# A change to a kernel

A Trainium2 kernel in raw Bass. Each change is traced through the code before it is run; then its result is given, and at the end why.

## The inputs

From the reference program:

~~~python
D_MODEL = 2048
BATCH = 1
SEQ = 256
DEPTH = 1
HG_HEADS = 8
HG_KDIM = 128
HG_VDIM = 128
HG_QF = HG_HEADS * HG_KDIM
HG_WIDTH = HG_HEADS * HG_VDIM
HG_CHUNK = 64
AT_HEADS = 16
AT_KV_HEADS = 2
AT_HEAD_DIM = 64
AT_GROUP = AT_HEADS // AT_KV_HEADS
AT_WIDTH = AT_HEADS * AT_HEAD_DIM
AT_KV_WIDTH = AT_KV_HEADS * AT_HEAD_DIM
WINDOW = 128
BLOCK = 128
D_FF = 4 * D_MODEL
EPS = 1e-6
SPLIT_SIZES = (HG_QF, HG_QF, HG_WIDTH, HG_WIDTH, AT_WIDTH, AT_KV_WIDTH, AT_KV_WIDTH, D_MODEL, D_MODEL)
D_IN = sum(SPLIT_SIZES)
N_DIFF_HEADS = 8
DIFF_QK_DIM = 64
DIFF_V_DIM = 2 * DIFF_QK_DIM
N_DSA_HEADS = 8
DSA_HEAD_DIM = 128
N_IDX_HEADS = 16
IDX_DIM = 64
INDEX_TOPK = 256
D_FF_2 = ((8 * D_MODEL // 3 + 255) // 256) * 256
ROPE_THETA = 500000.0
ROPE_FRACTION = 4
Q_BLOCK = 128
ADA_CHUNKS = 6
RMS_EPS = 1e-6
DIFF_Q = N_DIFF_HEADS * 2 * DIFF_QK_DIM
DIFF_K = N_DIFF_HEADS * 2 * DIFF_QK_DIM
DIFF_V = N_DIFF_HEADS * DIFF_V_DIM
DSA_Q = N_DSA_HEADS * DSA_HEAD_DIM
IDX_K = IDX_DIM
def setup_inputs(seed=0):
    out = dict(first_inputs(seed))
    for name, value in second_inputs(seed + 1).items():
        if name != "x":
            out[name + "_2"] = value
    return out
def setup_inputs(seed=0):
    import zlib
    import numpy as np
    out = dict(_drawn_inputs(seed))
    spreads = {}
    factors = {'q_norm': 3.48,
     'k_norm': 3.366,
     'sinks': 6.792,
     'g_attn_pre_2': 3.259,
     'g_attn_post_2': 4.676,
     'g_ffn_pre_2': 3.479,
     'g_ffn_post_2': 4.841,
     'lambda_q1_2': 64.0,
     'lambda_k1_2': 200.0,
     'lambda_q2_2': 4.103,
     'g_diff_sub_2': 5.543}
    for name, (base, spread) in spreads.items():
        noise = np.random.default_rng([zlib.crc32(name.encode()), seed]).standard_normal(out[name].shape)
        drawn = base * np.exp(spread * noise) if base else spread * noise
        out[name] = __import__('jax').numpy.asarray(drawn.astype(out[name].dtype))
    for name, factor in factors.items():
        out[name] = (out[name] * factor).astype(out[name].dtype)
    return out
~~~

## The kernel

This version passes the check below. Parts that the changes do not touch are left out, as marked.

~~~python
from contextlib import ExitStack
import numpy as np
import concourse.bass as bass
from concourse import mybir
F32 = mybir.dt.float32
F32R = mybir.dt.float32r
I32 = mybir.dt.int32
ACT = mybir.ActivationFunctionType
ALU = mybir.AluOpType
AX = mybir.AxisListType
P = 128
T = 256
D = 2048
ND = D // P
# ... lines 15 to 22 left out
Z_DQ, Z_DK, Z_DV, Z_SQ, Z_SK, Z_SV, Z_IQ, Z_IKW, Z_IK, Z_FF2 = 0, 8, 16, 24, 32, 33, 34, 42, 43, 32
C_NMIX, C_NFFN, C_GAPRE, C_GAPOST, C_GFPRE, C_GFPOST, C_C, C_LB, C_HG, C_GD, C_QN, C_KN = (
# ... lines 25 to 28 left out
class Layer:
    def __init__(self, before, steps, wide=None):
        self.panel = before.panel + sum(before.steps) if before else 0
        self.step = before.step + before.wide if before else 0
        self.steps = steps
        self.wide = len(steps) if wide is None else wide
L1 = Layer(None, [4] * 11, wide=9)
LG = Layer(L1, [4] * 8, wide=0)
# ... lines 37 to 44 stand in the diff
LF2 = Layer(L8B, ([4] * 12) * 2 + [4] * 6 + [3] * 4, wide=0)
N_PANELS = LF2.panel + sum(LF2.steps)
N_HALVES = 2 * N_PANELS
# ... lines 48 to 52 left out
ADA_FOLDS_AT = [2 * L4.panel + 2, 2 * LF1.panel + 2]
for c in range(4):
    up = LF1.panel + 32 * c
# ... lines 56 to 71 left out
PANEL_INC = 64
N_VECTORS = 14
N_SMALL = 10
def build(nc, x, norm_mix, w_in, lb_logits, hg_norm, q_norm, k_norm, sinks, w_hg_out, w_at_out,
# ... lines 76 to 84 left out
    with ctx:
        base = 16512
        def at(name, shape, dt, kb):
            return nc.alloc_sbuf_tensor_at(name, shape, dt, offset=base + int(kb * 1024))
# ... lines 89 to 91 left out
        hs = at("hs", [P, ND, 2 * T], F32R, 64)
# ... lines 93 to 102 left out
        te = at("te", [P, 4, T], F32, 172)
# ... lines 104 to 107 left out
        mix_rows = at("mix_rows", [P, 2, D], F32, 124)
        f_rows = at("f_rows", [P, 2, D], F32, 124)
        ff_rows = at("ff_rows", [P, 2, D], F32, 156)
# ... lines 111 to 117 left out
        ident = at("ident", [P, P], F32, 199)
# ... lines 119 to 128 left out
        dup = at("dup", [P, 2, P], F32, 202.5)
# ... lines 130 to 166 left out
        iw = sm_cols[:, 224:256].rearrange("p (b n) -> p b n", b=2)
# ... lines 168 to 182 left out
        mixed_rows = at("mixed_rows", [P, 2, 2, 512], F32, 104)
        pt1 = at("pt1", [P, 4, 3 * P], F32, 112)
        vt1 = at("vt1", [P, 2, P], F32, 118)
# ... lines 186 to 191 stand in the diff
        posi = at("posi", [P, T], I32, 180)
        ang = at("ang", [P, T], F32, 181)
        rnd = at("rnd", [P, T], F32, 182)
        red = at("red", [P, T], F32, 183)
        ps = ctx.enter_context(nc.psum_tensor("ps", [P, 8, 512], F32))
        sems = {}
        def sem(name):
            if name not in sems:
                sems[name] = ctx.enter_context(nc.semaphore(name))
            return sems[name]
        raw_loaded = [sem(f"raw_loaded{i}") for i in range(RAW_SLOTS)]
        wh_ready, wl_ready, half_used = sem("wh_ready"), sem("wl_ready"), sem("half_used")
        tile_done, half_copied, tile_summed = sem("tile_done"), sem("half_copied"), sem("tile_summed")
        ada_loaded = [sem(f"ada_loaded{i}") for i in range(4)]
        across_done, across_copied, across_summed = sem("across_done"), sem("across_copied"), sem("across_summed")
# ... lines 207 to 214 left out
        G_HG, G_AT = 5376, 5376 + D
        @block.sync
        def _(sp):
            slots = raw[:].rearrange("p s (k n) -> p s k n", k=KT_PANEL)
            def load(p, slot, parts):
                sp.wait_ge(wl_ready, 2 * p + 2)
                for n, (c0, width, src) in enumerate(parts):
                    inc = 16 if n < len(parts) - 1 else PANEL_INC - 16 * n
                    sp.dma_start(slots[:, slot, :, c0:c0 + width], src).then_inc(raw_loaded[slot], inc)
# ... lines 224 to 226 left out
            def small(dst, src, signal=small_loaded):
                loads[signal] += 1
                sp.dma_start(dst, src).then_inc(signal, 16)
# ... lines 230 to 271 left out
            for s in range(8):
                c0 = (G_HG, G_AT)[s % 2] + 512 * (s // 2)
# ... lines 274 to 297 left out
            for s in range(11):
                for k in range(4):
                    w = ks(win2, k)
                    c0 = {0: 4352, 1: 4864}.get(s, (3072, 3584, 0, 512, 1024, 1536, 2048, 2560)[s - 3])
# ... lines 302 to 338 left out
        FILL_MIX, FILL_MIXED, FILL_FFN, FILL_A, FILL_ATT, FILL_F = range(6)
# ... lines 340 to 369 left out
        def bank(t, n):
            return 4 * (t % 2) + n
        @block.tensor
        def _(pe):
            def step(p, dp, t, dt, tiles, rhs, panels=4, split=None, after={}, done=0):
                pe.wait_ge(tile_summed, 4 * (t + dt) + 4)
                last = len(tiles) - 1
                for h in range(done, 2 * panels):
                    slot = (2 * p + h) % WH_SLOTS
                    if split is not None:
                        pe.wait_ge(split[0], split[1] + 2 * h + 2)
                    pe.wait_ge(wl_ready, 2 * (p + dp) + h + 9)
                    for n, (c0, m) in enumerate(tiles):
                        b = bank(t, n)
                        for kk in range(2):
                            k = 2 * h + kk
                            w0 = 512 * kk + c0
                            nc.tensor.matmul(ps[0:m, b, :], wh[:, slot, w0:w0 + m], rhs(n, k), start=k == 0, stop=False)
                        for kk in range(2):
                            k = 2 * h + kk
                            w0 = 512 * kk + c0
                            mm = nc.tensor.matmul(ps[0:m, b, 0:T], wl[:, slot, w0:w0 + m], rhs(n, k)[:, 0:T],
                                                  start=False, stop=k == 4 * panels - 1)
                        if h == 2 * panels - 1 and n < last:
                            mm.then_inc(tile_done, 1 if n < last - 1 else 4 - last)
                    mm.then_inc(half_used, 1)
                    if h in after:
                        after[h]()
            def first_half():
                pe.wait_ge(tile_summed, 4)
                pe.wait_ge(sem("hs_lo"), 2)
                pe.wait_ge(wh_ready, 1)
                for n, (c0, m) in enumerate(FULL):
                    for k in range(2):
                        nc.tensor.matmul(ps[:, n, :], wh[:, 0, 512 * k + c0:512 * k + c0 + m], hs[:, k, :],
                                         start=k == 0, stop=False)
                pe.wait_ge(wl_ready, 9)
                for n, (c0, m) in enumerate(FULL):
                    for k in range(2):
# ... lines 409 to 415 stand in the diff
                        pe.wait_ge(split[0], split[1] + 2 * h + 2)
# ... lines 417 to 427 stand in the diff
                    if i:
                        mm.then_inc(half_used, 1)
                    elif h == last:
                        mm.then_inc(done, 1)
                for h in range(last + 1 - apart):
                    weights(h)
                    tokens(h, 0)
                    tokens(h, 1)
                    if h in after:
                        after[h]()
                for i in range(2):
                    for h in range(last + 1 - apart, last + 1):
                        if i == 0:
                            weights(h)
                        tokens(h, i)
            FULL = [(0, P), (P, P), (2 * P, P), (3 * P, P)]
            def from_hs(n, k):
# ... lines 445 to 514 left out
            def factors_of_x():
                pe.wait_ge(sem("row_diagonal"), 2)
                pe.wait_ge(tile_summed, 12)
# ... lines 518 to 538 left out
            nc.tensor.transpose(ps[:, 3, 0:ND], rows2[0:ND, :], ident[0:ND, 0:ND]).then_inc(sem("vectors_turned"), 1)
# ... lines 540 to 542 left out
            step(0, 0, 0, 0, FULL, from_hs, split=(sem("hs_lo"), 0), done=1,
                 after=dict([(h, first_turn_after(2 + h)) for h in range(1, 5)] + [(5, last_turns)]))
# ... lines 545 to 552 left out
            for d in range(2):
                pe.wait_ge(tile_summed, 20 + 4 * d)
                across(16 + 4 * d, 4, 4 * d, normed_part)
            for s in range(6, 10):
                if s < 8:
                    pe.wait_ge(sem("v_ready"), 2 * s - 10)
                step(4 * s, 0, s - 2, 0, FULL, from_hs)
            def query_sums():
                pe.wait_ge(tile_summed, 4 * 9 + 4)
# ... lines 562 to 580 left out
            def hg_states(h):
# ... lines 582 to 585 left out
                else:
                    pe.wait_ge(sem("v_ready"), 4)
# ... lines 588 to 606 left out
            def keys_double():
# ... lines 608 to 612 left out
                mm.then_inc(sem("keys_doubled"), 1)
            def values_turn():
# ... lines 615 to 617 left out
                mm.then_inc(sem("v_turned"), 1)
# ... lines 619 to 638 left out
            def swa_mix(u):
                g, heads = unit_heads(u)
                pe.wait_ge(sem("v_ready"), 5)
                pe.wait_ge(SWA["pt_ready"], 2 * (u + 1))
                v = vt1[:, :, 64 * (g // 2):64 * (g // 2) + 64]
                for part in range(3):
                    for j, m in enumerate(heads):
                        dst = ps[half(m), 6, (0, P, P)[part]:(P, T, T)[part]]
# ... lines 647 to 650 left out
            def heads_of_first(n):
# ... lines 652 to 668 left out
                if n == 25:
                    pe.wait_ge(sem("v_ready"), 5)
# ... lines 671 to 681 left out
            for s in range(8):
                if s < 2:
                    pe.wait_ge(tile_summed, 4 * LY.step + 4 + 4 * s)
                else:
                    pe.wait_ge(sem("gate_copied"), 2 * s - 2)
                across(LG.panel + 4 * s, 4, (2, 0)[s % 2], normed_part,
                       after={h: heads_of_first_after(8 * s + h) for h in range(8)})
# ... lines 689 to 716 left out
            for d in range(4):
                if d in (0, 2):
                    pe.wait_ge(sem("hs_lo"), ND * FILL_MIXED + (12, 16)[d // 2])
                across(L4.panel + 4 * d, 4, (4, 6, 0, 2)[d], mixed_part,
                       split=(sem("hs_lo"), ND * FILL_MIXED) if d == 0 else None,
                       after={2: out_turn_after(d - 1) if d else mixed_turn_after(3)})
            def ffn_chunk(c):
                t = LF1.step + 4 * c
                for s in range(4):
# ... lines 726 to 731 left out
                    step(LF1.panel + 4 * s, 32 * c, t + s, 0, FULL, from_hs,
                         split=(sem("hs_lo"), ND * FILL_FFN) if (c, s) == (0, 0) else None,
                         after={1: out_turn_after(3), 4: factors_across} if (c, s) == (0, 0) else {})
                pe.wait_ge(tile_summed, 4 * (t + 4) + 4)
                for d in range(4):
                    if d == 2:
                        pe.wait_ge(tile_summed, 4 * (t + 4) + 8)
                    across(LF1.panel + 32 * c + 16 + 4 * d, 4, (4, 6, 0, 2)[d], ff_part,
                           split=(sem("ff_lo"), 16 * c) if d == 0 else None, apart=4 if (c, d) == (3, 3) else 0)
            for c in range(4):
# ... lines 742 to 760 stand in the diff
                    for qt in range(2):
                        for i in (4 * f + 2 * j, 4 * f + 2 * j + 1):
                            mm = nc.tensor.matmul(ps[:, 4 + i % 4, QT[qt]],
                                                  z[half(i), Z_IQ + i // 2, qt * P:(qt + 1) * P],
                                                  z[half(i), Z_IK, 0:KEYS[qt]], start=True, stop=True)
# ... lines 766 to 791 left out
            def dsa_mix(u):
                pe.wait_ge(DSA["pt_ready"], 2 * (u + 1))
                for j in range(2):
                    mix(ps[:, 6, j * T:(j + 1) * T], vts, pt1[:, 2 * (u % 2) + j, :]).then_inc(DSA["mixed"], 1)
# ... lines 796 to 804 left out
            def diff_turn(u):
# ... lines 806 to 810 left out
                for i in range(3):
                    mm = nc.tensor.transpose(ps[:, 6, i * P:(i + 1) * P], smw1[:, u % 4, 0, i * P:(i + 1) * P],
                                             ident[:])
# ... lines 814 to 820 stand in the diff
            def heads_of_second(n):
                if n == 25:
                    index_prepare()
# ... lines 824 to 845 left out
                    pe.wait_ge(sem("spread_loaded"), 3)
                    pair_spreads(PN_DIFF, (5, 6, 7, 4))
            pe.wait_ge(across_summed, 36)
# ... lines 849 to 859 stand in the diff
                    for n, (c0, m) in enumerate(FULL):
                        if h == 0 and i:
                            pe.wait_ge(sem("proj_copied"), 4 * i - 3 + n)
                        for kk in range(2):
                            k = 2 * h + kk
                            w0 = 512 * kk + c0
                            sums = ps[:, n, 0:T]
                            nc.tensor.matmul(sums, wh[:, slot, w0:w0 + m], hs[:, k, 0:T], start=k == 0, stop=False)
                            nc.tensor.matmul(sums, wl[:, slot, w0:w0 + m], hs[:, k, 0:T], start=False, stop=False)
                            mm = nc.tensor.matmul(sums, wh[:, slot, w0:w0 + m], hs[:, k, T:2 * T], start=False,
# ... lines 870 to 872 left out
                    mm.then_inc(half_used, 1)
# ... lines 874 to 876 left out
            def values_part(k, c0):
                return hs[:, k, c0:c0 + P]
            def dsa_part(k, c0):
                return hs[:, k, c0:c0 + P]
            def diff_part(k, c0):
                return hs[:, 8 + k, c0:c0 + P]
            def heads_after(n):
                return lambda: heads_of_second(n)
            for d in range(2):
                pe.wait_ge(sem("proj_copied"), 22 + 2 * d)
                across(L7V.panel + 4 * d, 4, 2 * d, values_part,
                       after={h: heads_after(72 + 8 * d + h) for h in range(8)})
# ... lines 889 to 895 stand in the diff
                       after={h: heads_after(88 + 4 * s + h) for h in range(4)})
            for s in range(4):
                if s < 2:
# ... lines 899 to 901 left out
                across(L8B.panel + 2 * s, 2, 2 * s, diff_part,
                       split=(sem("hs_lo"), ND * FILL_ATT + 8) if s == 0 else None, apart=4 if s == 3 else 0)
# ... lines 904 to 920 left out
            for c in range(3):
                up = LF2.panel + 48 * c
                steps, panels = (8, 4) if c < 2 else (6, 3)
                for s in range(steps):
# ... lines 925 to 934 left out
                    after = {h: turn_after(1, 3 + h) for h in range(5)} if g == 0 else {}
                    if s:
                        after = {2: hidden_turn_after(c, g - 1, 2 * s - 2)}
                    across(up + 4 * s, 4, 2 * (g % 2), normed_part,
                           split=(sem("hs_lo"), ND * FILL_F) if g == 0 else None, after=after, done=sem("gate_done"))
                last = 8 * c + steps - 1
                for d in range(4):
# ... lines 942 to 945 left out
                    across(up + 4 * steps + panels * d, panels, 2 * d, ff_part,
                           split=(ff2_lo, 16 * c) if d == 0 else None, apart=4 if (c, d) == (2, 3) else 0,
                           after={2: hidden_turn_after(c, last, 2 * steps - 2)} if d == 0 else {})
# ... lines 949 to 954 left out
        def _(act):
            def feed(h, dp):
# ... lines 957 to 963 left out
                act.wait_ge(half_used, h + 2 * dp + 1)
# ... lines 965 to 989 left out
            def copy_halves(t, dt, p_end, dp, widths=(P, P, P, P)):
                last = len(widths) - 1
                for n, m in enumerate(widths):
                    if n < last:
                        act.wait_ge(tile_done, 3 * (t + dt) + n + 1)
                    else:
                        act.wait_ge(half_used, 2 * (p_end + dp) + 4)
                    act.wait_ge(tile_summed, 4 * (t + dt) + n + 5)
                    nc.scalar.activation(te[0:m, n, :], ps[0:m, bank(t, n), T:2 * T], ACT.Copy
                                         ).then_inc(half_copied, 1 if n < 3 and n < last else 4 - n)
# ... lines 1000 to 1030 left out
            def hs_high(f, j):
                for k in (2 * j, 2 * j + 1):
                    act.wait_ge(sem("hs_value"), ND * f + k + 1)
                    nc.scalar.activation(hs[:, k, 0:T], ts[:, k % 4, :], ACT.Copy).then_inc(sem("hs_hi"), 1)
            def rows_out(a, p_end, b, dst, d):
                for r in range(2):
                    if r == 0:
                        act.wait_ge(across_done, a + 1)
                    else:
                        act.wait_ge(half_used, 2 * p_end + 4)
                    nc.scalar.activation(dst[:, r, 512 * d:512 * d + 512], ps[:, b + r, :], ACT.Copy
                                         ).then_inc(across_copied, 1)
            def pair_squares(ns):
                for n in ns:
                    if n >= 2:
                        act.wait_ge(sem("pair_summed"), n - 1)
                    t0 = pair_norms[n][0]
                    nc.scalar.activation(psq[:, n % 2, :, :], z[:, t0:t0 + 2, :], ACT.Square
                                         ).then_inc(sem("pair_squared"), 1)
            def pair_roots(ns, b):
# ... lines 1051 to 1053 left out
                nc.scalar.activation(rstd[0:64, 1, :], ps[0:64, b, 0:T], ACT.Sqrt, bias=eps[0:64, :],
                                     scale=1.0 / 64).then_inc(sem("set_rooted"), 1)
# ... lines 1056 to 1060 left out
            nc.scalar.activation(cols[:, 0:ND], ps[:, 3, 0:ND], ACT.Copy).then_inc(sem("cols_ready"), 1)
            def x_square(t):
# ... lines 1063 to 1066 left out
                if t:
                    act.wait_ge(sem("x_squared"), 2)
                    nc.scalar.activation(x_root, x_sum, ACT.Sqrt, bias=eps, scale=1.0 / D).then_inc(sem("x_rooted"), 1)
            def first_high(j):
                act.wait_ge(sem("xn_turned"), j + 1)
                for a in range(2):
                    k = 2 * j + a
                    nc.scalar.activation(hs[:, k, 0:T], ps[:, 4 + j % 4, a * T:(a + 1) * T], ACT.Copy,
                                         scale=cols[:, C_NMIX + k:C_NMIX + k + 1]).then_inc(sem("hs_hi"), 1)
# ... lines 1076 to 1122 left out
            def hg_values(d):
                for i in range(2):
# ... lines 1125 to 1128 left out
                    nc.scalar.activation(z[:, Z_HI + 4 * d:Z_HI + 4 * d + 4, i * P:(i + 1) * P],
                                         ps[:, 4 * d + i, :].rearrange("p (h c) -> p h c", h=4), ACT.Copy,
                                         scale=x_root[:, i:i + 1]).then_inc(sem("v_ready"), 1)
# ... lines 1132 to 1146 left out
            for s in range(6, 11):
                for h in range(8):
# ... lines 1149 to 1166 left out
                    if (s, h) == (10, 1):
                        act.wait_ge(tile_summed, 4 * 7 + 12)
# ... lines 1169 to 1179 left out
            def keys_out(t0, n, count, b):
                act.wait_ge(sem("keys_doubled"), count)
                nc.scalar.activation(z[:, t0:t0 + n, :], ps[:, b, 0:n * T].rearrange("p (a t) -> p a t", a=n),
                                     ACT.Copy).then_inc(sem("keys_ready"), 1)
            def hg_token(h):
# ... lines 1185 to 1187 left out
                nc.scalar.activation(tok[:, h % 2, :, :], ps[:, 4, 0:T].rearrange("p (a c) -> p a c", a=2),
                                     ACT.Copy).then_inc(sem("hg_tok"), 1)
# ... lines 1190 to 1207 left out
            def swa_high(u):
                act.wait_ge(sem("ohg_lo"), 8)
                act.wait_ge(SWA["mixed"], 2 * (u + 1))
                nc.scalar.activation(oat[:, u, 0:T], ps[:, 6, 0:T], ACT.Copy).then_inc(SWA["out_hi"], 1)
            def heads_of_first(n):
                if n % 2 == 0 and 0 <= (n - 2) // 2 < 8:
                    hg_token((n - 2) // 2)
                if n == 20:
                    keys_out(Z_AK, 2, 1, 4)
                    act.wait_ge(sem("keys_ready"), 1)
# ... lines 1218 to 1225 left out
                if n == 24:
                    act.wait_ge(sem("v_turned"), 1)
                    nc.scalar.activation(vt1[:], ps[:, 7, 0:2 * P].rearrange("p (a c) -> p a c", a=2), ACT.Copy
                                         ).then_inc(sem("v_ready"), 1)
                if n == 28:
                    for h in range(8):
                        act.wait_ge(sem("hg_gated"), h // 2 + 1)
                        nc.scalar.activation(ohg[:, h, 0:T], z[:, Z_HI + h, :], ACT.Copy).then_inc(sem("ohg_hi"), 1)
# ... lines 1234 to 1239 left out
            def gates_out(s):
                if s:
                    act.wait_ge(sem("gate_stored"), 16 * s)
                for i in range(2):
                    if i == 0:
                        act.wait_ge(across_done, s + 3)
                    else:
                        act.wait_ge(half_used, 2 * (LG.panel + 4 * s) + 12)
# ... lines 1248 to 1334 left out
            act.dma_start(mask[:], k_causal).then_inc(sem("masks_loaded"), 16)
            def rope_roll(r):
                t0, n, w = ropes[r]
# ... lines 1338 to 1347 stand in the diff
                    act.wait_ge(sem("rope_sin"), r - 3)
                rows = roll_rows(w)
                for i, (to, frm, count) in enumerate(rows):
                    act.dma_start(rolled[to:to + count, r % 4, 0:n, :], z[frm:frm + count, t0:t0 + n, :]
# ... lines 1352 to 1377 left out
            def diff_pt(u):
# ... lines 1379 to 1382 left out
                nc.scalar.activation(pt1[:, u % 2, :], ps[:, 6, 0:3 * P], ACT.Copy).then_inc(DIFF["pt_ready"], 1)
            def diff_high(u):
                act.wait_ge(DIFF["mixed"], u + 1)
                nc.scalar.activation(z[:, Z_DV + u, :], ps[:, 7, 0:T], ACT.Copy).then_inc(DIFF["out_hi"], 1)
            def attention_high(tiles):
                for j in tiles:
                    src = z[:, (Z_SQ if j < 8 else Z_DV - 8) + j, :]
# ... lines 1390 to 1401 stand in the diff
                    rope_roll(ROLL_AT[n])
                if 33 <= n < 49 and (n - 33) % 4 < 2:
                    first = (n - 33) // 4 * 4 + (n - 33) % 4 * 2
# ... lines 1405 to 1410 left out
                if n == 88:
                    act.wait_ge(sem("row_spilled"), 16)
                    act.wait_ge(sem("hs_lo"), ND * FILL_ATT + 8)
                    act.dma_start(ga_row[:], row_spill[0:1, :].to_broadcast([P, D])).then_inc(sem("row_loaded"), 16)
# ... lines 1415 to 1420 left out
                if 81 <= n < 85:
                    act.wait_ge(DSA["out_hi"], 4)
                    act.wait_ge(half_used, 2 * (L7V.panel + 4) + n - 81 + 5)
# ... lines 1424 to 1427 left out
                if n == 90:
                    act.wait_ge(sem("spread_in"), 48)
                    nc.scalar.activation(spread[:], spread_in2[:], ACT.Copy).then_inc(sem("spread_loaded"), 1)
# ... lines 1431 to 1443 left out
                if n == 98:
                    pair_roots(PN_DIFF, 4)
                if n == 100:
# ... lines 1447 to 1457 stand in the diff
                        act.wait_ge(sem("proj_done"), 3 * i + n + 1)
                    else:
                        act.wait_ge(half_used, 2 * (L7N.panel + 4 * i + 4) + 4)
                    nc.scalar.activation(z[:, narrow_tile(i, n), :], ps[:, n, 0:T], ACT.Copy
                                         ).then_inc(sem("proj_copied"), 1)
            for i in range(6):
                p = L7N.panel + 4 * i
                for h in range(8):
                    if h == 7:
                        narrow_out(i)
                    feed(2 * p + h + 4, 0)
                    heads_of_second(2 * (p - L7.panel) + h)
            def values_out(d):
# ... lines 1471 to 1477 stand in the diff
                                         ps[:, 2 * d + i, :].rearrange("p (h c) -> p h c", h=4), ACT.Copy
                                         ).then_inc(sem("v_ready"), 1)
            for d in range(2):
                p = L7V.panel + 4 * d
                for h in range(8):
# ... lines 1483 to 1485 left out
                    heads_of_second(2 * (p - L7.panel) + h)
            for s in range(4):
                p = L8A.panel + 2 * s
                for h in range(4):
                    feed(2 * p + h + 4, 0)
# ... lines 1491 to 1497 stand in the diff
                    feed(2 * p + h + 4, 0)
                    if s and h == 1:
                        row_squares(R_MIXED, mix_rows, s - 1, across_summed, 38 + 2 * s)
            last = 8 * R_MIXED
            row_squares(R_MIXED, mix_rows, 2, across_summed, 44)
            row_square(last + 6, R_MIXED, mix_rows, 3, 0, across_summed, 47)
            row_roots(R_MIXED, 4, FIRST)
            feed(2 * LF2.panel, 0)
# ... lines 1506 to 1523 left out
            def gated(p, g, u):
# ... lines 1525 to 1530 left out
                for i in range(2):
                    if i == 0:
                        act.wait_ge(sem("gate_done"), g + 1)
                    else:
                        act.wait_ge(half_used, 2 * p + 12)
# ... lines 1536 to 1539 left out
            for c in range(2):
                for s in range(8):
                    gated(LF2.panel + 48 * c + 4 * s, 8 * c + s, 2 * s)
                for d in range(4):
                    p = LF2.panel + 48 * c + 32 + 4 * d
                    for h in range(8):
# ... lines 1546 to 1550 left out
                            act.dma_start(row_spill[1].rearrange("(j p) -> p j", p=P), gf, allow_slow_non_contiguous=True
                                          ).then_inc(sem("row_spilled"), 16)
                        if (c, d, h) == (1, 3, 0):
                            act.wait_ge(sem("row_spilled"), 32)
# ... lines 1555 to 1561 stand in the diff
                p = LF2.panel + 120 + 3 * d
                for h in range(6):
                    feed(2 * p + h + 4, 0)
# ... lines 1565 to 1567 left out
                    if d and h == 1:
                        row_squares(R_FF, ff_rows, d - 1, across_summed, 54 + 2 * d)
            row_square(8 * R_FF + 6, R_FF, ff_rows, 3, 0, across_summed, 63)
# ... lines 1571 to 1578 left out
        def _(dve):
# ... lines 1580 to 1609 left out
            def ada_fold(chunk):
# ... lines 1611 to 1614 left out
                nc.vector.tensor_reduce(ada_part[:].rearrange("p i j -> p j i"),
                                        ada_turned[:].rearrange("p (j i c) -> p j i c", i=4, c=32), AX.X, ALU.add
                                        ).then_inc(ada_folded, 1)
            def ada_close(chunk):
                dve.wait_ge(ada_back, 64 * (chunk + 1))
# ... lines 1620 to 1629 stand in the diff
                    nc.vector.tensor_tensor(dst, ps[:, bank(t, n), 0:T], te[:, n, :], ALU.add).then_inc(sem("dve_part"), 1)
                for n, dst in enumerate(tiles):
                    dve.wait_ge(sem("dve_part"), 4 * t + n + 1)
                    nc.vector.tensor_tensor(dst, dst, rstd[:, 0, :], ALU.mult
                                            ).then_inc(tile_summed, 1 if n < len(tiles) - 1 else 4 - n)
            def sums_of_x(tiles):
                for n, dst in enumerate(tiles):
                    total(0, 0, n, dst)
            def scale_first(tiles):
                dve.wait_ge(sem("rooted"), 1)
                dve.wait_ge(tile_summed, 12)
                for n, dst in enumerate(tiles):
                    nc.vector.tensor_tensor(dst, dst, rstd[:, 0, :], ALU.mult).then_inc(sem("dve_part"), 1)
            def summed(t, dt, n):
                dve.wait_ge(tile_summed, 4 * (t + dt) + n + 9)
# ... lines 1645 to 1667 left out
            def row_add(a, p_end, b, dst, src, d, r):
                if r == 0:
                    dve.wait_ge(across_done, a + 1)
                else:
                    dve.wait_ge(half_used, 2 * p_end + 4)
                c = slice(512 * d, 512 * d + 512)
                nc.vector.tensor_tensor(dst[:, r, c], src[:, r, c], ps[:, b + r, :], ALU.add).then_inc(across_summed, 1)
            def rows_add(a, p_end, b, dst, src, d):
                for r in range(2):
                    row_add(a, p_end, b, dst, src, d, r)
# ... lines 1678 to 1681 left out
            def rows_reduce(i, squares, tokens=slice(0, 2)):
                dve.wait_ge(sem("row_squared"), squares)
                nc.vector.tensor_reduce(row_sum[i][:, tokens], row_sq[i].rearrange("p (r d) -> p r d", r=2)[:, tokens, :],
                                        AX.X, ALU.add).then_inc(sem("row_reduced"), 1)
# ... lines 1686 to 1689 left out
            FILLS = [(R_A, x_rows, a_rows, a1, mod[:, 0:ND], FILL_A), (R_F, x_back, f_rows, a2, mod[:, 48:48 + ND], FILL_F)]
            def rows_normed(f, q, r):
                i, src, dst, _, _, _ = FILLS[f]
# ... lines 1693 to 1730 left out
            def pair_scale(ns, banks, part=None):
                for i, n in enumerate(ns):
                    if part is not None and n not in part:
                        continue
                    t0, _, _, gain = pair_norms[n]
# ... lines 1736 to 1744 left out
            nc.vector.memset(m8[:, 0, 2:4], 0.0).then_inc(half_used, WH_SLOTS)
            nc.vector.memset(m8[:, 0, 4:6], 0.0).then_inc(tile_summed, 8)
# ... lines 1747 to 2092 left out
            def rope_parts(r):
                t0, n, w = ropes[r]
# ... lines 2095 to 2103 left out
            def rope_add(r):
                t0, n, _ = ropes[r]
                dve.wait_ge(sem("rope_cos"), r + 1)
                nc.vector.tensor_tensor(z[:, t0:t0 + n, :], z[:, t0:t0 + n, :], ts[:, 2 * (r % 2):2 * (r % 2) + n, :],
                                        ALU.add).then_inc(sem("rope_done"), 1)
            def index_add(i):
                dve.wait_ge(sem("idx_relu"), i + 1)
                for qt in range(2):
                    if i:
                        dve.wait_ge(sem("idx_added"), 2 * i + qt - 1)
                    nc.vector.scalar_tensor_tensor(out=sc[:, QT[qt]], in0=rl[:, i % 4, QT[qt]],
                                                   scalar=iw[:, qt, i:i + 1], in1=sc[:, QT[qt]],
                                                   op0=ALU.mult, op1=ALU.add).then_inc(sem("idx_added"), 1)
# ... lines 2117 to 2136 left out
            def mask_and_max(v, u, scale, add):
                b = u % 4
                for j in range(2):
                    dve.wait_ge(v["scored"], 2 * u + j + 1)
                    nc.vector.scalar_tensor_tensor(out=smw1[:, b, j, :], in0=ps[:, 4 + j, 0:SC], scalar=scale,
                                                   in1=add[:], op0=ALU.mult, op1=ALU.add).then_inc(v["masked"], 1)
# ... lines 2143 to 2164 left out
            def diff_weigh(u):
# ... lines 2166 to 2173 left out
                for qt in range(2):
                    p1, p2 = smw1[:, b, 0, QT[qt]], smw1[:, b, 1, QT[qt]]
                    dve.wait_ge(DIFF["weighted"], 4 * u + qt + 1)
                    nc.vector.scalar_tensor_tensor(out=p1, in0=p1, scalar=rs4[:, b, qt:qt + 1], in1=p2,
                                                   op0=ALU.mult, op1=ALU.add).then_inc(DIFF["weighted"], 1)
# ... lines 2179 to 2184 left out
            def heads_of_second(n):
# ... lines 2186 to 2193 left out
                if n == 32:
                    modulate(a2, 64, C_GFPRE, 1.0)
                    modulate(ga, 32, C_GAPOST, 0.0)
# ... lines 2197 to 2203 stand in the diff
                    pick(n - 50)
                if n == 58:
                    select()
# ... lines 2207 to 2221 left out
            for s in range(3):
                for h in range(8):
                    feed(2 * (L7.panel + 4 * s) + h + 4, 0)
                    heads_of_second(8 * s + h)
                if s == 0:
                    dve.wait_ge(sem("xt_spilled"), 64)
# ... lines 2228 to 2236 stand in the diff
            def mixed_gain(d, r, count):
                rows_gain(mix_rows, ga_row, d, r, count)
            def mixed_into_x(r):
                for d in range(4):
                    c = slice(512 * d, 512 * d + 512)
                    dve.wait_ge(sem("row_gained"), 2 * d + r + 1)
                    nc.vector.scalar_tensor_tensor(out=x_back[:, r, c], in0=mix_rows[:, r, c],
                                                   scalar=row_root[R_MIXED][:, r:r + 1], in1=x_back[:, r, c],
                                                   op0=ALU.mult, op1=ALU.add).then_inc(sem("row_updated"), 1)
            last = 8 * R_MIXED
            for s in range(3):
                p = L8B.panel + 2 * s
                for h in range(4):
                    feed(2 * p + h + 4, 0)
                    if s and h == 2:
                        if s == 1:
                            dve.wait_ge(sem("row_loaded"), 16)
# ... lines 2254 to 2270 stand in the diff
            rows_invert(R_MIXED, 5, OTHERS)
            rows_reduce(R_F, last + 11, FIRST)
            mixed_into_x(1)
# ... lines 2274 to 2298 left out
            for c in range(2):
                for s in range(8):
                    gated(LF2.panel + 48 * c + 4 * s, 8 * c + s, 2 * s)
                for d in range(4):
                    p = LF2.panel + 48 * c + 32 + 4 * d
                    for h in range(8):
# ... lines 2305 to 2307 left out
                        if (c, d, h) == (1, 1, 0):
                            dve.wait_ge(ada_read, 12)
                            modulate(gf, 80, C_GFPOST, 0.0)
# ... lines 2311 to 2317 stand in the diff
                for d in range(4):
                    c = slice(512 * d, 512 * d + 512)
                    dve.wait_ge(sem("row_gained"), 8 + 2 * d + r + 1)
                    nc.vector.scalar_tensor_tensor(out=x_back[:, r, c], in0=ff_rows[:, r, c],
                                                   scalar=row_root[R_FF][:, r:r + 1], in1=x_back[:, r, c],
                                                   op0=ALU.mult, op1=ALU.add).then_inc(sem("row_updated"), 1)
            last = 8 * R_FF
            for d in range(4):
                p = LF2.panel + 120 + 3 * d
                for h in range(6):
# ... lines 2328 to 2330 left out
                    if d and h == 2:
                        if d == 1:
                            dve.wait_ge(sem("row_loaded"), 32)
# ... lines 2334 to 2346 stand in the diff
            ff_into_x(1)
    return nc
def constants():
# ... lines 2350 to 2353 left out
    for w, width in enumerate((64, 128)):
        n = width // 4
# ... lines 2356 to 2396 left out
~~~

## The check

Each version is built for the chip and then run in the instruction-level simulator with its race detector on. The run must end, and the outputs must be finite and agree with the reference within bounds. A version can fail by a data race, a semaphore race, a deadlock, NaN or inf, wrong values, a read of memory that it has not written, or a refusal by the build. The simulator fills memory that was never written with NaN and refuses most reads of bytes that still belong to an earlier tile.

## Change 1, to the kernel above

~~~diff
--- before.py
+++ after.py
@@ -37,8 +37,9 @@
 LY = Layer(LG, [4] * 4, wide=0)
 L4 = Layer(LY, [4] * 4, wide=0)
 LF1 = Layer(L4, [4] * 32, wide=16)
-L7 = Layer(LF1, [4] * 3)
-L7N = Layer(L7, [4] * 6, wide=0)
+L7 = Layer(LF1, [4] * 2)
+L7S = Layer(L7, [4], wide=0)
+L7N = Layer(L7S, [4] * 6, wide=0)
 L7V = Layer(L7N, [4] * 2, wide=0)
 L8A = Layer(L7V, [2] * 4, wide=0)
 L8B = Layer(L8A, [2] * 4, wide=0)
@@ -186,6 +187,7 @@
         vtd = at("vtd", [P, 2, 8, P], F32, 172)
         vts = at("vts", [P, 2, P], F32, 121)
         rl = at("rl", [P, 4, SC], F32, 112)
+        short_rows = at("short_rows", [P, 2, T], F32, 108)
         sc = at("sc", [P, SC], F32, 118)
         selm = at("selm", [P, SC], F32, 119.5)
         rolled = at("rolled", [P, 4, 2, T], F32, 184)
@@ -409,7 +411,7 @@
                         mm = nc.tensor.matmul(ps[:, n, 0:T], wl[:, 0, 512 * k + c0:512 * k + c0 + m], hs[:, k, 0:T],
                                               start=False, stop=False)
                 mm.then_inc(half_used, 1)
-            def across(p, panels, b, lhs, split=None, after={}, apart=0, done=across_done):
+            def across(p, panels, b, lhs, split=None, after={}, apart=0, done=across_done, width=512):
                 last = 2 * panels - 1
                 def weights(h):
                     if split is not None:
@@ -417,11 +419,11 @@
                     pe.wait_ge(wl_ready, 2 * p + h + 9)
                 def tokens(h, i):
                     slot = (2 * p + h) % WH_SLOTS
-                    sums = ps[:, b + i, :]
+                    sums = ps[:, b + i, 0:width]
                     for kk in range(2):
                         k = 2 * h + kk
                         hi, lo = lhs(k, i * P), lhs(k, T + i * P)
-                        w = slice(512 * kk, 512 * kk + 512)
+                        w = slice(512 * kk, 512 * kk + width)
                         nc.tensor.matmul(sums, hi, wh[:, slot, w], start=k == 0, stop=False)
                         nc.tensor.matmul(sums, hi, wl[:, slot, w], start=False, stop=False)
                         mm = nc.tensor.matmul(sums, lo, wh[:, slot, w], start=False, stop=k == 2 * last + 1)
@@ -742,19 +744,16 @@
                 ffn_chunk(c)
             rows_turns(0)
             def index_prepare():
-                pe.wait_ge(tile_summed, 4 * L8B.step + 8)
-                nc.tensor.matmul(ps[:, 7, 0:T], dup[0:64, 0, :], z[0:64, Z_IKW, :], start=True, stop=True
-                                 ).then_inc(sem("keys_doubled"), 1)
-                for kt in range(2):
-                    nc.tensor.transpose(ps[:, 6, kt * P:(kt + 1) * P], z[:, Z_SV, kt * P:(kt + 1) * P], ident[:])
-                    mm = nc.tensor.transpose(ps[:, 6, 2 * P + 16 * kt:2 * P + 16 * kt + 16],
-                                             z[64:80, Z_IKW, kt * P:(kt + 1) * P], ident[64:80, 64:80])
-                mm.then_inc(sem("v_turned"), 1)
+                pe.wait_ge(sem("v_ready"), 13)
+                for a in range(2):
+                    for i in range(2):
+                        mm = nc.tensor.transpose(ps[:, 7, a * T + i * P:a * T + (i + 1) * P],
+                                                 short_rows[:, i, a * P:(a + 1) * P], ident[:])
+                    mm.then_inc(sem("keys_doubled"), 1)
             def index_scores(f):
                 if f == 0:
                     pe.wait_ge(sem("rope_done"), 6)
-                    pe.wait_ge(sem("v_ready"), 7)
-                    pe.wait_ge(sem("keys_ready"), 2)
+                    pe.wait_ge(sem("keys_ready"), 3)
                 else:
                     pe.wait_ge(sem("idx_relu"), 4 * f)
                 for j in range(2):
@@ -814,7 +813,7 @@
                 mm.then_inc(DIFF["turned"], 1)
             def diff_mix(u):
                 pe.wait_ge(DIFF["pt_ready"], u + 1)
-                pe.wait_ge(sem("v_ready"), 9 if u < 4 else 11)
+                pe.wait_ge(sem("v_ready"), 15 if u < 4 else 17)
                 if u:
                     pe.wait_ge(DIFF["out_hi"], u)
                 mix(ps[:, 7, 0:T], vtd[:, :, u, :], pt1[:, u % 2, :]).then_inc(DIFF["mixed"], 1)
@@ -849,11 +848,14 @@
             step(L7.panel, 0, L7.step, 0, FULL, from_hs, split=(sem("hs_lo"), ND * FILL_A),
                  after={h: turn_after(0, 3 + h) for h in range(5)})
             step(L7.panel + 4, 0, L7.step + 1, 0, FULL, from_hs)
-            step(L7.panel + 8, 0, L7.step + 2, 0, FULL[:2] + [(2 * P, 80)], from_hs)
+            pe.wait_ge(tile_summed, 4 * L7.step + 12)
+            def short_part(k, c0):
+                return hs[:, k, c0:c0 + P]
+            across(L7S.panel, 4, bank(L7.step, 0), short_part, width=336)
             def narrow_step(i):
                 p = L7N.panel + 4 * i
                 if i == 0:
-                    pe.wait_ge(tile_summed, 4 * L8B.step + 4)
+                    pe.wait_ge(tile_summed, 4 * L8B.step + 8)
                 for h in range(8):
                     slot = (2 * p + h) % WH_SLOTS
                     pe.wait_ge(wl_ready, 2 * p + h + 9)
@@ -889,7 +891,7 @@
             pe.wait_ge(sem("hs_lo"), ND * FILL_ATT + 8)
             for s in range(4):
                 if s < 2:
-                    pe.wait_ge(sem("v_ready"), 9 + 2 * s)
+                    pe.wait_ge(sem("v_ready"), 15 + 2 * s)
                 else:
                     pe.wait_ge(across_copied, 2 * s - 2)
                 across(L8A.panel + 2 * s, 2, 2 * (s % 2), dsa_part,
@@ -1338,10 +1340,8 @@
                 act.wait_ge(sem("rolled_clear"), 1)
                 if r < 4:
                     act.wait_ge(tile_summed, 4 * (L7.step + r // 2) + 12)
-                elif r == 4:
-                    act.wait_ge(tile_summed, 4 * L8B.step + 8)
-                elif r == 5:
-                    act.wait_ge(sem("keys_ready"), 2)
+                elif r < 6:
+                    act.wait_ge(sem("keys_ready"), r - 2)
                 else:
                     act.wait_ge(sem("proj_copied"), 2 * (r - 5))
                 if r >= 4:
@@ -1390,12 +1390,10 @@
                     nc.scalar.activation(hs[:, j, 0:T], src, ACT.Copy).then_inc(sem("hs_hi"), 1)
             def heads_of_second(n):
                 if n == 25:
-                    keys_out(Z_IK, 1, 2, 7)
-                    act.wait_ge(sem("v_turned"), 2)
-                    nc.scalar.activation(vts[:], ps[:, 6, 0:2 * P].rearrange("p (a c) -> p a c", a=2), ACT.Copy
-                                         ).then_inc(sem("v_ready"), 1)
-                    nc.scalar.activation(iw, ps[:, 6, 2 * P:2 * P + 32].rearrange("p (a c) -> p a c", a=2), ACT.Copy,
-                                         scale=1.0 / 32).then_inc(sem("v_ready"), 1)
+                    for a, t0 in enumerate((Z_SK, Z_IK)):
+                        act.wait_ge(sem("keys_doubled"), a + 2)
+                        nc.scalar.activation(z[:, t0, :], ps[:, 7, a * T:(a + 1) * T], ACT.Copy
+                                             ).then_inc(sem("keys_ready"), 1)
                 if n < 5:
                     hs_high(0, 3 + n)
                 if n in ROLL_AT:
@@ -1447,11 +1445,28 @@
                     for j in range(4):
                         act.wait_ge(sem("pair_normed"), 10 + j)
                         attention_high((8 + 2 * j, 9 + 2 * j))
+            def short_out():
+                for i in range(2):
+                    if i == 0:
+                        act.wait_ge(across_done, 39)
+                    else:
+                        act.wait_ge(half_used, 2 * (L7S.panel + 4) + 4)
+                    sums = ps[:, bank(L7.step, 0) + i, :]
+                    nc.scalar.activation(short_rows[:, i, 0:P], sums[:, 0:P], ACT.Copy).then_inc(sem("v_ready"), 1)
+                    nc.scalar.activation(short_rows[:, i, P:T].rearrange("p (a c) -> p a c", a=2),
+                                         sums[:, T:T + 64].unsqueeze(1).to_broadcast([P, 2, 64]), ACT.Copy
+                                         ).then_inc(sem("v_ready"), 1)
+                    nc.scalar.activation(vts[:, i, :], sums[:, P:T], ACT.Copy).then_inc(sem("v_ready"), 1)
+                    nc.scalar.activation(iw[:, i, :], sums[:, T + 64:T + 80], ACT.Copy, scale=1.0 / 32
+                                         ).then_inc(sem("v_ready"), 1)
             for s in range(3):
                 for h in range(8):
                     feed(2 * (L7.panel + 4 * s) + h + 4, 0)
                     heads_of_second(8 * s + h)
-                copy_halves(L7.step + s, 0, L7.panel + 4 * s + 4, 0, widths=(P,) * 4 if s < 2 else (P, P, 80))
+                if s < 2:
+                    copy_halves(L7.step + s, 0, L7.panel + 4 * s + 4, 0)
+                else:
+                    short_out()
             def narrow_out(i):
                 for n in range(4):
                     if n < 3:
@@ -1471,7 +1486,7 @@
                 act.wait_ge(sem("rope_done"), 18)
                 for i in range(2):
                     if i == 0:
-                        act.wait_ge(across_done, 39 + d)
+                        act.wait_ge(across_done, 40 + d)
                     else:
                         act.wait_ge(half_used, 2 * (L7V.panel + 4 * d) + 12)
                     nc.scalar.activation(vtd[:, i, 4 * d:4 * d + 4, :],
@@ -1491,7 +1506,7 @@
                     heads_of_second(2 * (p - L7.panel) + h)
                 if s == 0:
                     act.wait_ge(DIFF["scored"], 16)
-                rows_out(40 + s, p + 2, 2 * (s % 2), mix_rows, s)
+                rows_out(41 + s, p + 2, 2 * (s % 2), mix_rows, s)
             for s in range(4):
                 p = L8B.panel + 2 * s
                 for h in range(4 if s < 3 else 0):
@@ -1555,7 +1570,7 @@
                             act.dma_start(gf_row[:], row_spill[1:2, :].to_broadcast([P, D])
                                           ).then_inc(sem("row_loaded"), 16)
                     if c == 0:
-                        rows_out(48 + d, p + 4, 2 * d, ff_rows, d)
+                        rows_out(49 + d, p + 4, 2 * d, ff_rows, d)
             for s in range(6):
                 gated(LF2.panel + 96 + 4 * s, 16 + s, 2 * s)
             for d in range(4):
@@ -1620,10 +1635,9 @@
                 sums = mod[:, 8 * chunk:8 * chunk + 8]
                 link(nc.vector.tensor_reduce(sums, ada_quarters[:].rearrange("p r j -> p j r"), AX.X, ALU.add))
                 nc.vector.tensor_tensor(sums, sums, bada[:, 8 * chunk:8 * chunk + 8], ALU.add).then_inc(ada_read, 1)
-            def total(t, dt, n, dst, m=P, inc=1):
+            def total(t, dt, n, dst):
                 dve.wait_ge(half_copied, 4 * (t + dt) + n + 1)
-                nc.vector.tensor_tensor(dst, ps[0:m, bank(t, n), 0:T], te[0:m, n, :], ALU.add
-                                        ).then_inc(tile_summed, inc)
+                nc.vector.tensor_tensor(dst, ps[:, bank(t, n), 0:T], te[:, n, :], ALU.add).then_inc(tile_summed, 1)
             def totals_of_x(t, tiles):
                 for n, dst in enumerate(tiles):
                     dve.wait_ge(half_copied, 4 * t + n + 1)
@@ -2197,7 +2211,7 @@
                     nc.vector.memset(row_sum[R_MIXED], 0.0).then_inc(sem("gain_ready"), 1)
                     dve.wait_ge(sem("masks_loaded"), 64)
                     link(nc.vector.tensor_copy(sc[:], mask[:]))
-                    dve.wait_ge(sem("v_ready"), 7)
+                    dve.wait_ge(sem("v_ready"), 13)
                 if 34 <= n < 50:
                     index_add(n - 34)
                 if 50 <= n < 58:
@@ -2228,9 +2242,6 @@
                 if s < 2:
                     for n in range(4):
                         total(L7.step + s, 0, n, z[:, Z_IQ + 4 * s + n, :])
-                else:
-                    for n, (t0, m) in enumerate(((Z_SK, P), (Z_SV, P), (Z_IKW, 80))):
-                        total(L7.step + s, 0, n, z[0:m, t0, :], m=m, inc=2 if m < P else 1)
             for n in range(24, 104):
                 feed(2 * L7.panel + n + 4, 0)
                 heads_of_second(n)
@@ -2254,17 +2265,17 @@
                         for r in range(2):
                             mixed_gain(s - 1, r, last + 2 * s - 1 + r)
                 dve.wait_ge(across_copied, 2 * s + 2)
-                rows_add(44 + s, p + 2, 2 * s, mix_rows, mix_rows, s)
+                rows_add(45 + s, p + 2, 2 * s, mix_rows, mix_rows, s)
             for r in range(2):
                 mixed_gain(2, r, last + 5 + r)
             dve.wait_ge(across_copied, 8)
-            row_add(47, LF2.panel, 6, mix_rows, mix_rows, 3, 0)
+            row_add(48, LF2.panel, 6, mix_rows, mix_rows, 3, 0)
             rows_reduce(R_MIXED, last + 7, FIRST)
             mixed_gain(3, 0, last + 7)
             rows_invert(R_MIXED, 4, FIRST)
             dve.wait_ge(sem("xt_reloaded"), 32)
             mixed_into_x(0)
-            row_add(47, LF2.panel, 6, mix_rows, mix_rows, 3, 1)
+            row_add(48, LF2.panel, 6, mix_rows, mix_rows, 3, 1)
             feed(2 * LF2.panel, 0)
             rows_reduce(R_MIXED, last + 12, OTHERS)
             mixed_gain(3, 1, last + 12)
@@ -2311,7 +2322,7 @@
                             nc.vector.memset(row_sum[R_FF], 0.0).then_inc(sem("gain_ready"), 1)
                     if c:
                         dve.wait_ge(across_copied, 8 + 2 * d + 2)
-                        rows_add(52 + d, p + 4, 2 * d, ff_rows, ff_rows, d)
+                        rows_add(53 + d, p + 4, 2 * d, ff_rows, ff_rows, d)
             for s in range(6):
                 gated(LF2.panel + 96 + 4 * s, 16 + s, 2 * s)
             def ff_into_x(r):
@@ -2334,13 +2345,13 @@
                         for r in range(2):
                             rows_gain(ff_rows, gf_row, d - 1, r, last + 2 * d - 1 + r)
                 if d < 3:
-                    rows_add(56 + d, p + 3, 2 * d, ff_rows, ff_rows, d)
-            row_add(59, N_PANELS, 6, ff_rows, ff_rows, 3, 0)
+                    rows_add(57 + d, p + 3, 2 * d, ff_rows, ff_rows, d)
+            row_add(60, N_PANELS, 6, ff_rows, ff_rows, 3, 0)
             rows_reduce(R_FF, last + 7, FIRST)
             rows_gain(ff_rows, gf_row, 3, 0, last + 7)
             rows_invert(R_FF, 8, FIRST)
             ff_into_x(0)
-            row_add(59, N_PANELS, 6, ff_rows, ff_rows, 3, 1)
+            row_add(60, N_PANELS, 6, ff_rows, ff_rows, 3, 1)
             rows_reduce(R_FF, last + 8, OTHERS)
             rows_gain(ff_rows, gf_row, 3, 1, last + 8)
             rows_invert(R_FF, 9, OTHERS)
~~~

### Trace

1. The diff, hunk by hunk.
 - Layers: L7 has 2 wide steps, and a new L7S has one step of 4 panels with wide=0.
 - `short_rows` takes 2 KiB at 108.
 - `across` gains `width` for its PSUM and weight slices.
 - `index_prepare` does four transposes into bank 7 and increments `keys_doubled` twice. `v_turned` is gone here.
 - `index_scores`, `diff_mix` and the L8A loop have new `keys_ready` and `v_ready` counts.
 - The third L7 step becomes `across(L7S...)` on banks from `bank(L7.step, 0)`. The narrow wait moves to +8.
 - `rope_roll` waits on `keys_ready` for r=4 and 5.
 - ACT n==25 has two copies from bank 7. `short_out` writes `short_rows`, `vts` and `iw`.
 - Indices on `across_done` rise by one. `total` is simplified, and the DVE totals of s=2 are removed.

2. Layer numbers. L1 is wide 9, LF1 is wide 16, so L7.step = 25. L8B.step was 28 and is now 27. Panels are unchanged: L7S.panel = L7.panel + 8, and L7N follows at +12. The loops over `L7.panel + 4 * s` still hit the same halves.

3. Is the short product's bank free? `bank(25, 0)` = 4, so it writes banks 4 and 5. `tile_summed` starts at 8, so step t leaves 4t+12. The wait is 4*25+12 = 112, which is step 25 summed, the last user of banks 4 to 7. Narrow work uses banks 0 to 3. Its wait is 4*27+8 = 116, meaning step 26 summed; the old value was 4*28+4 = 116. Both hold.

4. Column layout. The old tiles were 0:128 (SK), 128:256 (SV) and 256:336 (64 index keys, 16 weights). `short_out` takes 0:128, 256:320 twice, 128:256 and 320:336. These agree. Width 336 fits one 512-column bank, and each `w = slice(512*kk, 512*kk+336)` stays inside the loaded columns. The three products per k match the former precision split.

5. `across_done`. `values_out` waited for 39 at d=0, so 38 increments come earlier, and `short_out` at 39 is the next. Values become 40 and 41. `rows_out(41+s)` waits for 42 onward, L8B uses 46 onward, and the ffn indices follow. For i=1, `half_used` at 2*(L7S.panel+4)+4 has the form of `values_out`: 2*panel+12. It covers the last half's second token group. Consistent.

6. `v_ready`. It is 4 from `hg_values` and 5 from `vt1`. `short_out` adds 4 per i, giving 13. `vtd` then gives 15 and 17. The waits of 13, 15 and 17 follow. `index_prepare` at 13 also means ACT has finished reading banks 4 and 5 before later scores enter them.

7. Removed waits. `index_prepare` lost `tile_summed` 112+; PE already waited for 116 at `narrow_step(0)`, so bank 7's old sums were read. `v_turned` had ordered `vts` and `iw`; they now come through `v_ready` 13. Their DVE reader waits for 13, and PE has waited for 13 too.

8. Keys. `keys_doubled` is 1 from the first layer, then 2 after a=0 and 3 after a=1. `keys_ready` was 1 and becomes 2, then 3. `rope_roll` r=4 asks for 2 and r=5 for 3. Could r=4 be rolled at n=24, before ACT issues the copies at 25? `ROLL_AT` is left out, so this stays undecided. At n=25 the copies stand before the roll check, which would be safe.

9. Space and writers. `short_rows` occupies 108 to 110, inside `mixed_rows` (104 to 112), a first-layer buffer whose consumers precede the ffn. `rl` begins at 112 and `vts` at 121, past `selm` (119.5 to 121). Other buffers over 104 to 112 are not all printed. All `short_rows` columns 0:256 are written for both i before PE reads them. Transposes are fp32 in, fp32 out, with an fp32 `ident`; legal.

10. Values of the transposes. For a=0, i=0 and 1 fill columns 0:128 and 128:256 with SK by token. For a=1, columns 256:384 and 384:512 get the duplicated keys in both 64-partition halves, replacing the `dup` product. Right.

11. Do PE and ACT meet in bank 7? PE issues T(a=0,i=0), then T(a=0,i=1), whose completion raises `keys_doubled` to 2. It goes straight on to T(a=1,i=0) and T(a=1,i=1), with no wait between. ACT at n=25 runs `act.wait_ge(sem("keys_doubled"), a + 2)` with a=0, passes at 2, and reads `ps[:, 7, 0:T]`. Meanwhile PE may still be writing `ps[:, 7, T:2T]`. The columns are disjoint, but both are bank 7 over all four quadrants.

12. Does anything close that? ACT's wait for 3 stands after its first copy. PE has no wait on `keys_ready` before the second pair. The Trainium skill's PSUM page says a TensorE write and a ScalarE read of one bank and quadrant at once raise a collision, even at disjoint columns. It says ordering must be by bank, not by address. In the old code, bank 7 had a single product before its increment, and bank 6 was read only after all four transposes, by `v_turned`. `across` puts its two token groups in separate banks. So this overlap is newly introduced.

13. Timing. ACT's last `short_out` copy releases PE's `v_ready` wait. ACT then has only feeds and light head work before n=25, so it may well be parked on the wait when a=0 completes. If ACT comes late, no physical overlap occurs, yet no semaphore orders the accesses.

14. Weighing. Counts, columns and banks elsewhere agree. The unseen `ROLL_AT` is a lesser risk. The first fault expected is the unordered PE write of bank 7's second half beside ACT's read of its first half, to be reported as a PSUM bank conflict. Some doubt remains whether disjoint columns in that short window get flagged.

Verdict before the run: it fails with a data race (chance of passing: 36 in 100).

### Result

The version failed with a data race.

~~~text
PsumBankConflict: PSUM bank conflict (core 0): Activation READ(ps) and the earlier PE WRITE(ps) both use PSUM bank 7, partitions 0-31, and nothing orders them: the earlier instruction is PE instruction #7216 and engine Activation is only synchronized with PE instructions through #7214.
Prior Instruction I-9160 :  PE Matmult out=[dt.float32@ps_set+3968:[[4096, 128], [1, 128]]] in=[dt.float32@ident_78_set:[[128, 128], [1, 128]], dt.float32@short_rows_120_set+384:[[512, 128], [1, 128]]] start_tensor_calc=True stop_tensor_calc=True is_transpose=True tile_size=(128, 128) tile_position=(0, 0)  update:S[keys_doubled]++1
Current Instruction I-17586 : ACT Activation wait:S[keys_doubled]>=2 out=[dt.float32@z_57_set+8192:[[12288, 128], [1, 256]]] in=[dt.float32@ps_set+3584:[[4096, 128], [1, 256]], 0, 1, 0] func=ActivationFunctionType.Copy  update:S[keys_ready]++1
~~~

## Trying a fix

Steps 11 and 12 found this fault. PE #7216 is the last transpose, writing `ps` at 3968 = 7*512 + 384; ACT's copy at 3584 waits for `keys_doubled` >= 2, which covers PE only through #7214. Both copies must wait for 3, after all four transposes.

~~~diff
--- before.py
+++ after.py
@@ -1392,5 +1392,5 @@
                 if n == 25:
                     for a, t0 in enumerate((Z_SK, Z_IK)):
-                        act.wait_ge(sem("keys_doubled"), a + 2)
+                        act.wait_ge(sem("keys_doubled"), 3)
                         nc.scalar.activation(z[:, t0, :], ps[:, 7, a * T:(a + 1) * T], ACT.Copy
                                              ).then_inc(sem("keys_ready"), 1)
~~~

Count 3 is raised by the last transpose, so bank 7 has no PE write open when ACT reads it. The later users in `index_scores` wait for `keys_ready` 3, after both copies. No deadlock is added: ACT already waited for 3 before leaving the loop, and the transposes need only `v_ready` 13. The remaining risk is hidden behind this fault: the left-out `ROLL_AT`, waits in `rope_parts`, and other buffers over 108 to 110. Chance of passing: 77 in 100.

The patched version passed the check.

The pass bears out that the first copy, the only one whose wait changed in effect, lacked the order after all four transposes; the patched version was not run on a chip. The patch cures the fault. It gives up only the overlap of the first copy with the second pair, which was the fault itself, and leaves the change whole. Another place to mend is PE: a wait for `keys_ready` 2 before the second pair of transposes. That was not tried.

## Why change 1 failed

The deciding rule is in the Trainium skill's PSUM page: two engines are kept apart by bank and quadrant, not by address. Before the change, one signal followed all the writes into each bank that ACT read here, so its wait left no write open. A chip would be harmed if the two overlap: the page reports `PSUM_COLLISION` and mostly wrong read data even at disjoint columns. The failing version was not run on a chip.

The trace in hindsight. The forecast was right. Steps 11 and 12 decided it.

One loose value: step 7 says "`index_prepare` lost `tile_summed` 112+". The removed wait was `4 * L8B.step + 8` with the old step 28, that is 112 + 8 = 120. Its conclusion stands, since 116 is still awaited in `narrow_step(0)`.

Step 8 rested on `ROLL_AT`, which is left out. The patched version keeps the same rope waits and passes, so that doubt is settled in the simulator. The doubt in step 14, whether disjoint columns get flagged, is settled: they do.

To carry over. When several transposes into one PSUM bank signal in stages, check that the reader's first wait covers every write to that bank in the quadrants it reads, or that the later writes wait for that read. Disjoint columns of one bank and quadrant still conflict between TensorE and ScalarE.
